# A change to a kernel

A Trainium2 kernel in raw Bass. Each change is traced through the code before it is run; then its result is given, and at the end why.

## The inputs

From the reference program:

~~~python
D_MODEL = 1024
BATCH = 1
SEQ = 512
DEPTH = 2
GRID_W = 64
CTX_LEN = 256
N_MIXERS = 2
EXPAND = 2
D_BRANCH = EXPAND * D_MODEL
FNET_GROUPS = 8
FNET_GROUP_DIM = D_BRANCH // FNET_GROUPS
RET_QK_DIM = 256
RET_HEADS = D_MODEL // RET_QK_DIM
RET_V_DIM = D_BRANCH // RET_HEADS
RET_CHUNK = 128
RET_IN_DIM = 2 * RET_HEADS * RET_QK_DIM + 2 * D_BRANCH
ROPE_BASE = 10000.0
EPS = 1e-6
N_FNET_LAYERS = (DEPTH + 1) // 2
N_RET_LAYERS = DEPTH // 2
kernel_name = 'hybrid_fnet_retention_dit_trunk'
_drawn_inputs = setup_inputs
def setup_inputs(seed: int = 0) -> dict:
    key = jax.random.key(seed)
    ks = jax.random.split(key, 16)
    f32 = jnp.float32
    nrm = lambda k, s: jax.random.normal(k, s, f32)
    return {
        'x': nrm(ks[0], (BATCH, SEQ, D_MODEL)),
        'c': nrm(ks[1], (BATCH, D_MODEL)),
        'ctx': nrm(ks[2], (BATCH, CTX_LEN, D_MODEL)),
        'c_ctx': nrm(ks[3], (D_MODEL,)),
        'norm_g': 1.0 + 0.02 * nrm(ks[4], (DEPTH, D_MODEL)),
        'ada_w': nrm(ks[5], (DEPTH, D_MODEL, 3 * D_MODEL)) * (0.5 * D_MODEL ** -0.5),
        'ada_b': 0.01 * nrm(ks[6], (DEPTH, 3 * D_MODEL)),
        'fnet_w_in': nrm(ks[7], (N_FNET_LAYERS, D_MODEL, 2 * D_BRANCH)) * D_MODEL ** -0.5,
        'fnet_w_out': nrm(ks[8], (N_FNET_LAYERS, D_BRANCH, D_MODEL)) * D_BRANCH ** -0.5,
        'ret_w_in': nrm(ks[9], (N_RET_LAYERS, D_MODEL, RET_IN_DIM)) * D_MODEL ** -0.5,
        'ret_w_out': nrm(ks[10], (N_RET_LAYERS, D_BRANCH, D_MODEL)) * D_BRANCH ** -0.5,
        'ret_decay': (-5.0 - jnp.arange(RET_HEADS, dtype=f32))[None, None, :]
                     + 0.1 * nrm(ks[11], (N_RET_LAYERS, 2, RET_HEADS)),
        'final_g': 1.0 + 0.02 * nrm(ks[12], (D_MODEL,)),
    }
def setup_inputs(seed=0):
    import zlib
    import numpy as np
    out = dict(_drawn_inputs(seed))
    spreads = {}
    factors = {'norm_g': 6.865, 'ada_b': 4.977, 'final_g': 2.888}
    for name, (base, spread) in spreads.items():
        noise = np.random.default_rng([zlib.crc32(name.encode()), seed]).standard_normal(out[name].shape)
        drawn = base * np.exp(spread * noise) if base else spread * noise
        out[name] = __import__('jax').numpy.asarray(drawn.astype(out[name].dtype))
    for name, factor in factors.items():
        out[name] = (out[name] * factor).astype(out[name].dtype)
    return out
~~~

## The kernel

This version passes the check below. Parts that the changes do not touch are left out, as marked.

~~~python
from contextlib import ExitStack
import numpy as np
import concourse.bass as bass
from concourse import mybir
F32 = mybir.dt.float32
F32R = mybir.dt.float32r
I32 = mybir.dt.int32
ALU = mybir.AluOpType
ACT = mybir.ActivationFunctionType
P = 128
D = 1024
KT = D // P
LAT, CTX = 512, 256
TOK = LAT + CTX
TT = TOK // P
DB = 2048
FT = DB // P
GROUPS, GDIM = 8, 256
HEADS, QK, DV = 4, 256, 512
# ... lines 20 to 30 left out
SLOT_Z = SLOT_U + 2 * GROUPS
Z_PER = 6
SLOT_OUT0 = SLOT_Z + Z_PER * GROUPS
SLOT_HEAD = SLOT_OUT0 + 2 * KT
# ... lines 35 to 43 left out
DOTS = 4 * GROUPS
RING_OUT0, RING_HEAD, RING_OUT1 = SLOT_OUT0 - DOTS, SLOT_HEAD - DOTS, SLOT_OUT1 - DOTS
# ... lines 46 to 48 left out
DONE0 = 4
# ... lines 50 to 59 left out
    _, bufs, first, before = PHASES[phase]
# ... lines 61 to 104 left out
def build(nc, x_lat, x_ctx, x_rows, small_in, cond_in, decay_in, stream, tables_in, middle_in,
          middle_w_in, rope_in, out):
    ctx = ExitStack()
    with ctx:
        def sb(name, shape, dt=F32):
            return ctx.enter_context(nc.sbuf_tensor(name, shape, dt))
        def sem(name):
            return ctx.enter_context(nc.semaphore(name))
# ... lines 113 to 117 left out
        gate = sb("gate", [P, FT * TOK])
# ... lines 119 to 125 left out
        mod1 = sb("mod1", [P, 32, 2])
        amul = sb("amul", [P, 2, KT, 2])
        fmul = sb("fmul", [P, KT, 2])
        dc = sb("dc", [P, KT, 2])
        ones = sb("ones", [P, P])
        ident = sb("ident", [P, P])
        eps = sb("eps", [P, 1])
# ... lines 133 to 135 left out
        banks = ctx.enter_context(nc.psum_tensor("banks", [P, 8 * 512], F32))
        def bank(b, n=512, off=0, parts=P):
            return banks[0:parts, 512 * b + off:512 * b + off + n]
        def f32(ap):
            return ap.bitcast(F32)
        def one(ap, i):
            return ap[:, bass.ds(i, 1), :].rearrange("p a n -> p (a n)")
        h_hi = hreg[:, 0:KT * TOK].rearrange("p (k t) -> p k t", k=KT)
        h_lo = hreg[:, KT * TOK:2 * KT * TOK].rearrange("p (k t) -> p k t", k=KT)
        xl, xc = xreg[:, 0:KT * LAT], xreg[:, KT * LAT:KT * TOK]
        TAIL = 8192
        sq_t = gate[:, TAIL:TAIL + 2 * TOK].rearrange("p (b n) -> p b n", b=2)
        cos_t = gate[:, TAIL + 1536:TAIL + 2048]
        sin_t = gate[:, TAIL + 2048:TAIL + 2560]
        acc_t = gate[:, TAIL + 2560:TAIL + 2560 + TOK]
# ... lines 151 to 156 stand in the diff
            return kk if kk < 12 else kk - 12
        cond_rows = gate[:, 9216:9216 + 2 * D].rearrange("p (v n) -> p v n", v=2)
        gate1 = gate[:, 0:FT * LAT].rearrange("p (f t) -> p f t", f=FT)
        x3 = xl.rearrange("p (k t) -> p k t", k=KT)
        xc3 = xc.rearrange("p (k t) -> p k t", k=KT)
        x_tok = gate[:, 0:TT * D].rearrange("p (t n) -> p t n", t=TT)
        folded = gate[:, TT * D:TT * D + 3 * D].rearrange("p (i n) -> p i n", i=3)
        hf = [[hreg[:, (2 * part + kind) * KT * NF:(2 * part + kind + 1) * KT * NF].rearrange(
            "p (k n) -> p k n", k=KT) for kind in range(2)] for part in range(2)]
        hf_pair = [hreg[:, 2 * part * KT * NF:2 * (part + 1) * KT * NF].rearrange(
            "p (i k n) -> p i k n", i=2, k=KT) for part in range(2)]
        diag = gate[:, TT * D + P:TT * D + P + TOK]
        rstd0 = gate[:, TT * D + P + TOK:TT * D + P + 2 * TOK]
# ... lines 170 to 207 left out
        def g0(kk, part):
            r = wreg if kk < 8 else hreg
            o = (kk % 8) * 2 * TOK + part * TOK
            return r[:, o:o + TOK]
# ... lines 212 to 245 left out
        hi_done, split_done, slot_done = sem("hi_done"), sem("split_done"), sem("slot_done")
# ... lines 247 to 265 left out
        x_normed, h_made = sem("x_normed"), sem("h_made")
        hhi_done, hlo_done = sem("h_hi_done"), sem("h_lo_done")
        q_copied, ds_done = sem("q_copied"), sem("ds_done")
        nyq_vec = sem("nyq_vec")
        z_done, gated = sem("z_done"), sem("gated")
        ghi, glo = sem("g_hi_done"), sem("g_lo_done")
        x1_done, sq_done, acc_done = sem("x1_done"), sem("sq_done"), sem("acc_done")
        scaled, sum_sq_done = sem("x_scaled"), sem("sum_sq_done")
# ... lines 274 to 279 stand in the diff
        warm, pool_step = sem("root_table_loaded"), sem("gpsimd_step")
        step, rest_done, ln_done = sem("vector_step"), sem("rest_done"), sem("ln_done")
        turned, summed = sem("turned"), sem("turn_summed")
        qkhi, qklo = sem("qk_hi_done"), sem("qk_lo_done")
        z1_done, vhi, vlo = sem("z1_done"), sem("v_hi_done"), sem("v_lo_done")
        dist_set, expo_done, exp_done = sem("dist_set"), sem("expo_done"), sem("exp_done")
        strip_done = sem("strip_done")
# ... lines 287 to 295 left out
        def _(sp):
# ... lines 297 to 302 left out
            def used(t):
                if START[t] == "P":
                    sp.wait_ge(ada_used, START[:t].count("P") + 1)
                else:
                    sp.wait_ge(early_dot, 2 * START[:t].count("D") + 2)
# ... lines 308 to 355 left out
            for h in range(2):
                c = slice(LAT // 2 * h, LAT // 2 * (h + 1))
                for a, b in ((POOL_TILES, 6), (6, KT)):
                    sp.wait_ge(out_vec, (KT - POOL_TILES) * h + b - POOL_TILES)
                    sp.dma_start(out[a:b].rearrange("m p t -> p m t")[:, :, c],
                                 x3[:, a:b, c]).then_inc(s_out, 16)
                    if h == 0 and b == 6:
                        sp.wait_ge(out_pool, POOL_TILES)
                        sp.dma_start(out[0:POOL_TILES].rearrange("m p t -> p m t")[:, :, c],
                                     tmp_t[:, 0:POOL_TILES, c]).then_inc(s_out, 16)
            sp.wait_ge(s_out, 16 * 6)
        @block.gpsimd
        def _(pool):
            steps = [0]
            def link(instruction):
                steps[0] += 1
                instruction.then_inc(pool_step, 1)
                pool.wait_ge(pool_step, steps[0])
            def decay_first():
# ... lines 375 to 393 left out
                pool.tensor_scalar(d[7], d[3], -1.0, 1.0, ALU.mult, ALU.add).then_inc(rest_done, 1)
# ... lines 395 to 413 left out
            pool.memset(ones[:, :], 1.0).then_inc(ones_set, 1)
            pool.memset(mid_rows_f, 0.0).then_inc(mid_zero, 1)
            pool.memset(ident[:, :], 0.0).then_inc(ident_set, 1)
# ... lines 417 to 431 left out
            def fold_sum(n):
# ... lines 433 to 436 left out
                pool.tensor_tensor(fold[:, n % 2, 0:512], raw[:, buf, 0:512], raw[:, buf, 512:1024],
                                   ALU.add).then_inc(sum_done, 1)
# ... lines 439 to 446 left out
            for part in range(2):
                pool.memset(f32(mid_s[part]), 0.0).then_inc(mid_zero, 1)
# ... lines 449 to 457 left out
            for k in range(KT):
                pool.tensor_tensor(tmp_t[:, k, :], tmp_t[:, k, :], rstd0, ALU.mult).then_inc(x_normed, 1)
# ... lines 460 to 507 left out
            def norm_head(h):
                for i in range(1, 4):
# ... lines 510 to 512 left out
                    pool.tensor_tensor(head_rstd, head_rstd, p_f[:, i % 2, :],
                                       ALU.add).then_inc(oacc, 1)
# ... lines 515 to 519 left out
            def head(h, first):
                if not first:
                    norm_head(h - 1)
                def sums(n):
# ... lines 524 to 526 left out
                    pool.tensor_tensor(turn[2], turn[2], turn[3], ALU.add).then_inc(summed, 1)
# ... lines 528 to 540 left out
            for h in range(2):
                c = slice(LAT // 2 * h, LAT // 2 * (h + 1))
                pool.wait_ge(rstd_done, 3 + h)
# ... lines 544 to 548 left out
        def _(act):
            def hi(phase, n, r, i=0, per=0, halves=(0, 1)):
                buf, landed = raw_at(phase, n)
                act.wait_ge(s_raw[buf], raw_step(phase, per) * i + landed if per else landed)
                for a in halves:
                    c = slice(a * SLOT // 2, (a + 1) * SLOT // 2)
                    act.wait_ge(slot_done, 2 * r + (a + 1 - 4 + DONE0))
                    act.activation(ring[:, n % 2, 0, c], raw[:, buf, c], ACT.Copy).then_inc(hi_done, 1)
            def fold_hi(n):
                t = SLOT_U + n
                for a in range(2):
                    c = slice(a * SLOT // 2, (a + 1) * SLOT // 2)
                    act.wait_ge((sum_done, diff_done)[a], n + 1)
                    act.wait_ge(slot_done, 2 * t + (a + 1 - 4 + DONE0))
                    act.activation(ring[:, n % 2, 0, c], fold[:, n % 2, c], ACT.Copy).then_inc(hi_done, 1)
# ... lines 564 to 567 left out
            act.activation(small[:, 0:1], eps[:, :], ACT.Sqrt).then_inc(warm, 1)
            act.sem_inc(hi_done, 2 * SLOT_U)
            def x_root(t):
# ... lines 571 to 574 left out
                act.activation(tok_rstd[:, t:t + 1], tok_ss[:, t:t + 1], ACT.Sqrt, scale=1.0 / D,
                               bias=eps[:, :]).then_inc(tok_root, 1)
            def x_hi(i):
                for half, src in ((0, folded[:, i, :]), (1, x_tok[:, 2 * i + 1, :])):
                    act.wait_ge(pair_done, 2 * i + half + 1)
                    act.activation(xs[2 * i + half][:, 0, :], src, ACT.Copy).then_inc(xs_hi, 1)
# ... lines 581 to 583 left out
            act.activation(x_tok[:, 0, :], x_tok[:, 0, :], ACT.Copy,
                           scale=tok_rstd[:, 0:1]).then_inc(xa_done, 1)
# ... lines 586 to 591 left out
            act.activation(x_tok[:, 4, :], x_tok[:, 4, :], ACT.Copy,
                           scale=tok_rstd[:, 4:5]).then_inc(xa_done, 1)
# ... lines 594 to 599 left out
            for k in range(KT):
                act.wait_ge(dft_done, k + 1)
                b = 2 * (k % 3)
                src = banks[:, 512 * b:512 * b + 1024].rearrange("p (i n) -> p i n", i=2)
                for v, a, o, n in HF_PARTS:
                    act.activation(hf_pair[0][:, :, k, a:a + n], src[:, :, o:o + n], ACT.Copy,
                                   scale=fmul[:, k, v:v + 1]).then_inc(hf_hi, 1)
# ... lines 607 to 610 left out
            act.activation(feat[0], xreg[:, 0:FEAT_COLS], ACT.Copy).then_inc(feat_hi, 1)
            act.wait_ge(s_mid, 32)
            act.activation(mid_rows, mid_rows_f, ACT.Copy).then_inc(mid_hi, 1)
            act.activation(mid_w[0], mid_w_f, ACT.Copy).then_inc(mid_hi, 1)
            def u_hi(g):
                act.wait_ge(slot_done, 2 * (SLOT_U + 2 * g + 1) + 2 + DONE0)
                if g >= 2:
                    act.wait_ge(f_done, g - 1)
                for kind in range(2):
                    act.activation(u_s[g % 2][0][:, kind, :], bank(2 * (g % 2) + kind, NF),
                                   ACT.Copy).then_inc(u_hi_done, 1)
            def copy_q(g):
                act.wait_ge(f_done, g + 1)
                act.wait_ge(ds_done, 2 * g + 2)
                act.activation(q_f, bank(5, NF), ACT.Copy).then_inc(q_copied, 1)
            act.sem_inc(z_done, 8)
            act.wait_ge(rest_done, 1)
            act.activation(dk[:, 7, :], dk[:, 7, :], ACT.Ln).then_inc(ln_done, 1)
            for g in range(GROUPS):
# ... lines 630 to 639 left out
                if g == 0:
                    act.wait_ge(mid_mm, 1)
                    act.activation(mid_s[0][0:GROUPS, :], bank(7, NF, parts=GROUPS),
                                   ACT.Copy).then_inc(mid_s_hi, 1)
                    act.wait_ge(rstd_row_mm, 1)
                    act.activation(rstd0, banks[:, 4 * 512:4 * 512 + TOK], ACT.Copy).then_inc(rstd_row, 1)
            act.wait_ge(slot_done, 2 * SLOT_Z + DONE0)
            for k in range(KT):
                act.wait_ge(h_made, 2 * k + 2)
                act.activation(h_hi[:, k, :], tmp_t[:, k, :], ACT.Copy).then_inc(hhi_done, 1)
# ... lines 650 to 654 left out
            def g_hi(kk):
                act.wait_ge(gated, 8 * (kk // 2) + 8)
                act.activation(g0(kk, 0), gate0[:, gate0_at(kk), :], ACT.Copy).then_inc(ghi, 1)
            def gates(jj, q, split=None, first=False, last=False):
                j = 2 * jj + q
                if split is not None:
                    act.wait_ge(gated, 8 * split + 8)
                    for half in range(2):
                        act.activation(g0_hi_at(2 * split + half), one(gate0, 2 * split + half),
                                       ACT.Copy).then_inc(ghi, 1)
# ... lines 665 to 672 left out
                for half in range(2):
                    for a, b, src in ((0, LAT, bank(3 * q + half)),
                                      (LAT, TOK, bank(7 if first else 3 * q + 2, CTX, CTX * half))):
                        kk = 2 * j + half if split is not None else gate0_at(2 * j + half)
                        act.activation(one(gate0[:, :, a:b], kk), src, ACT.Silu).then_inc(z_done, 1)
            gates(0, 0, first=True)
            gates(0, 1)
            with act.Fori(1, 3) as jj:
                gates(jj, 0, 2 * jj - 2)
                gates(jj, 1, 2 * jj - 1)
            gates(3, 0)
            gates(3, 1, last=True)
            for kk in range(8, 14):
                g_hi(kk)
            hi("out0", 2, RING_OUT0 + 2)
            hi("out0", 3, RING_OUT0 + 3)
            g_hi(14)
# ... lines 690 to 702 stand in the diff
            x1_tile(1, 1)
            with act.Fori(1, 3) as jj:
                for q in range(2):
                    hi("out0", 4 + 2 * q + 2 - 4, 4 * jj + (RING_OUT0 + 2 * q + 2), jj, 4)
                    hi("out0", 4 + 2 * q + 3 - 4, 4 * jj + (RING_OUT0 + 2 * q + 3), jj, 4)
                    x1_tile(2 * jj + q, q)
            hi("out0", 14, RING_OUT0 + 14)
# ... lines 710 to 722 stand in the diff
                else:
# ... lines 724 to 735 stand in the diff
                    if i == 3:
                        act.wait_ge(oacc, 3 * h + 1)
                    dst = head_rstd if i == 0 else p_f[:, i % 2, :]
                    act.activation(dst, bank(2 + i), ACT.Square).then_inc(osq, 1)
            def o_root(h):
                act.wait_ge(oss, h + 1)
                act.activation(head_rstd, bank(6), ACT.Sqrt, scale=1.0 / DV,
                               bias=eps[:, :]).then_inc(oroot, 1)
            def g1_hi(kk):
# ... lines 745 to 748 left out
                act.activation(g1(kk, 0), gate1[:, kk, :], ACT.Copy).then_inc(ghi, 1)
            def head(h, first=False, last=False):
                def used(s):
                    if last and s + 2 >= HEAD_PER:
                        hi("out1", s + 2 - HEAD_PER, RING_OUT1 + s + 2 - HEAD_PER)
                    else:
                        hi("head", s + 2, HEAD_PER * h + (RING_HEAD + s + 2), h, HEAD_PER)
                def turned_hi(n, dst):
                    for i in range(2):
                        act.wait_ge(summed, 4 * h + 2 * n + i + 1)
                        act.activation(dst[:, i, 0:LAT], turn[2 * i],
                                       ACT.Copy).then_inc(qkhi, 1)
                def silu(i, b):
                    act.activation(one(gate1, 4 * h + i), bank(b), ACT.Silu).then_inc(z1_done, 1)
                used(0)
# ... lines 764 to 772 stand in the diff
                used(5)
                act.activation(k_s[0][:, 0, LAT:TOK], bank(3, CTX), ACT.Copy).then_inc(qkhi, 1)
                act.activation(k_s[0][:, 1, LAT:TOK], bank(5, CTX), ACT.Copy).then_inc(qkhi, 1)
                turned_hi(1, k_s[0])
                used(6)
                silu(2, 7)
                used(7)
                act.wait_ge(expo_done, 5 * h + 2)
# ... lines 781 to 787 left out
                for t in range(TT):
                    act.activation(v_s[0][:, t, :], bank(V_BANK[t]), ACT.Copy).then_inc(vhi, 1)
                if last:
                    act.wait_ge(ogated, 12)
                for t in range(TT):
# ... lines 793 to 798 left out
                    act.activation(p_s[0][:, t % 2, :], p_f[:, t % 2, :],
                                   ACT.Copy).then_inc(phi, 1)
# ... lines 801 to 809 left out
            act.activation(dk[:, 1, 0:1], eps[:, :], ACT.Sqrt).then_inc(warm, 1)
# ... lines 811 to 820 left out
            def x2_sq(m, q):
                act.wait_ge(x1_done, m + (2 * KT + 1 + 4))
                act.wait_ge(acc_done, m + (2 * KT + 4))
                act.activation(sq_t[:, q, 0:LAT], one(x3, m), ACT.Square).then_inc(sq_done, 1)
# ... lines 825 to 834 left out
            for m in range(POOL_TILES):
                act.activation(tmp_t[:, m, 0:LAT], x3[:, m, :], ACT.Copy,
                               scale=g_final[:, m:m + 1]).then_inc(gained, 1)
            act.activation(dk[:, 1, 0:1], eps[:, :], ACT.Sqrt).then_inc(warm, 1)
            act.wait_ge(acc_done, 7 + (2 * KT + 4))
            for h in range(2):
                c = slice(LAT // 2 * h, LAT // 2 * (h + 1))
                act.wait_ge(x2_half, h + 1)
                act.activation(sq_t[:, 1, c], x3[:, KT - 1, c], ACT.Square).then_inc(sq_half, 1)
                act.wait_ge(sum_sq_done, 3 + h)
                src = bank(0, 2) if h == 0 else banks[:, 6 * 512:8 * 512].rearrange(
                    "p (b n) -> p b n", b=2)[:, :, 0]
                act.activation(tok_rms[:, 2 * h:2 * h + 2], src, ACT.Sqrt, scale=1.0 / D,
                               bias=eps[:, :]).then_inc(end_root, 1)
                act.wait_ge(rows_spread, 2 * h + 2)
                act.activation(rstd_t[:, c], bank(3 + 2 * h, LAT // 2), ACT.Copy).then_inc(rstd_done, 1)
            c = slice(LAT // 2, LAT)
            act.wait_ge(out_pool, 2 * POOL_TILES)
            act.dma_start(out[0:POOL_TILES].rearrange("m p t -> p m t")[:, :, c],
                          tmp_t[:, 0:POOL_TILES, c]).then_inc(s_out, 16)
        @block.vector
        def _(dve):
            steps = [0]
            def link(instruction):
                steps[0] += 1
                instruction.then_inc(step, 1)
                dve.wait_ge(step, steps[0])
            def lo(phase, n, r, halves=(0, 1)):
                buf = raw_at(phase, n)[0]
                for a in halves:
                    c = slice(a * SLOT // 2, (a + 1) * SLOT // 2)
                    dve.wait_ge(hi_done, 2 * r + (a + 1))
                    dve.tensor_tensor(ring[:, n % 2, 1, c], raw[:, buf, c],
                                      f32(ring[:, n % 2, 0, c]), ALU.subtract).then_inc(split_done, 1)
# ... lines 869 to 886 left out
            def ada_dot(n, part, used, i=0, per=0):
                buf, landed = raw_at("z", n)
                dve.wait_ge(s_raw[buf], raw_step("z", per) * i + landed if per else landed)
                for v in range(2):
                    dve.wait_ge(split_done, 2 * used + (v + SPLIT0))
                    dve.tensor_tensor_reduce(out=dot_out, in0=raw[:, buf, :], in1=cond_rows[:, v, :],
                                             scale=1.0, scalar=0.0, op0=ALU.mult, op1=ALU.add,
                                             accum_out=dots[:, part, v:v + 1]).then_inc(split_done, 1)
# ... lines 895 to 905 left out
            def multiplier(layer, scale):
                g = g_norm[layer].unsqueeze(2).to_broadcast([P, KT, 2])
                link(dve.tensor_scalar(scale, scale, 1.0, 0.0, ALU.add, ALU.add))
                dve.tensor_tensor(amul[:, layer, :, :], scale, g, ALU.mult).then_inc(mods, 1)
            dve.sem_inc(split_done, 2 * SLOT_U + SPLIT0)
            dve.sem_inc(ds_done, 2)
            dve.sem_inc(x1_done, 4)
            dve.sem_inc(acc_done, 3)
            dve.memset(eps[:, :], EPS).then_inc(eps_set, 1)
            dve.memset(mod_t[:, :, :], 0.0).then_inc(mod_zero, 1)
            def x_rstd(t):
                dve.wait_ge(tok_root, t + 1)
                dve.reciprocal(tok_rstd[:, t:t + 1], tok_rstd[:, t:t + 1]).then_inc(tok_rstd_done, 1)
            def x_fold(i):
# ... lines 920 to 930 left out
                dve.scalar_tensor_tensor(out=folded[:, i, :], in0=b, scalar=r, in1=a, op0=ALU.mult,
                                         op1=ALU.add).then_inc(pair_done, 1)
# ... lines 933 to 940 left out
            def early(t):
                src, s_landed, landed = ada_slot(t)
# ... lines 943 to 945 left out
                for v in range(2):
                    dve.wait_ge(early_dot, 2 * d + v)
                    dve.tensor_tensor_reduce(out=dot_out, in0=src, in1=cond_rows[:, v, :],
                                             scale=1.0, scalar=0.0, op0=ALU.mult, op1=ALU.add,
# ... lines 950 to 969 left out
            def transform_lo(k):
                dve.wait_ge(hf_hi, 2 * k + 2)
                b = 2 * (k % 3)
                src = banks[:, 512 * b:512 * b + 1024].rearrange("p (i n) -> p i n", i=2)
                dve.tensor_copy(dc[:, k, :], src[:, 0, 0:NB + 1:NB]).then_inc(row_shift, 1)
# ... lines 975 to 1012 left out
            dve.reciprocal(dk[:, 4, :], dk[:, 4, :]).then_inc(rest_done, 1)
# ... lines 1014 to 1051 left out
            for k in range(KT):
                dve.wait_ge(hhi_done, k + 1)
                dve.tensor_tensor(h_lo[:, k, :], tmp_t[:, k, :], f32(h_hi[:, k, :]),
                                  ALU.subtract).then_inc(hlo_done, 1)
# ... lines 1056 to 1060 left out
            def gates(jj, q, split=None, first=False, last=False):
# ... lines 1062 to 1069 left out
                if first:
                    sum_diff(GROUPS - 1)
                    dve.wait_ge(f_done, GROUPS)
                    dve.tensor_copy(nyq_p, bank(6, NF, parts=GROUPS)).then_inc(nyq_vec, 1)
# ... lines 1074 to 1106 left out
            columns(mod1[:, :, :], 16, 4 * KT, ((0, KT, bias0[:, 16:24]), (KT, 4 * KT, bias1)))
            multiplier(1, mod1[:, 2 * KT:3 * KT, :])
            g_lo(14)
            g_lo(15)
            lo("out0", 4, RING_OUT0 + 4)
            lo("out0", 5, RING_OUT0 + 5)
            dve.wait_ge(glo, FT)
            dve.memset(acc_t, 0.0).then_inc(acc_done, 1)
            dve.wait_ge(s_xl2, 16)
            dve.wait_ge(s_xc2, 16)
            def x1_tile(m, banks_lc, used):
                dve.wait_ge(slot_done, 2 * used + (2 + DONE0))
                for v, x in enumerate((x3, xc3)):
# ... lines 1120 to 1131 stand in the diff
                x1_squares(m, m)
            with dve.Fori(1, 3) as jj:
                for q in range(2):
                    lo("out0", 2 * q + 2, 4 * jj + (RING_OUT0 + 2 * q + 2))
                    lo("out0", 2 * q + 3, 4 * jj + (RING_OUT0 + 2 * q + 3))
# ... lines 1137 to 1158 stand in the diff
                dve.scalar_tensor_tensor(out=h_lo[:, k, a:b], in0=tmp_t[:, k, a:b],
                                         scalar=mod1[:, 8 + k, v:v + 1], in1=f32(h_hi[:, k, a:b]),
                                         op0=ALU.add, op1=ALU.subtract).then_inc(hlo_done, 1)
# ... lines 1162 to 1174 stand in the diff
            def o_norm(h, first, end):
                dve.wait_ge(orstd, h + 1)
                for i in range(first, end):
                    if i >= 2:
                        dve.wait_ge(ogated, 4 * h + i - 1)
                    dve.tensor_tensor(p_f[:, i % 2, :], bank(2 + i), head_rstd,
                                      ALU.mult).then_inc(onorm, 1)
            def last_products():
                dve.wait_ge(z1_done, 4 * HEADS)
                for i in range(4):
                    dve.wait_ge(osq, 4 * (HEADS - 1) + i + 1)
                    g = gate1[:, FT - 4 + i, :]
                    dve.tensor_tensor(g, bank(2 + i), g, ALU.mult).then_inc(onorm, 1)
            def last_norm():
                dve.wait_ge(orstd, HEADS)
                for i in (1, 3):
                    dve.wait_ge(onorm, FT - 3 + i)
                    g = gate1[:, FT - 4 + i, :]
                    dve.tensor_tensor(g, g, head_rstd, ALU.mult).then_inc(vec_gated, 1)
            def g1_lo(kk):
                dve.wait_ge(ghi, FT + kk + 1)
                dve.tensor_tensor(g1(kk, 1), gate1[:, kk, :], f32(g1(kk, 0)),
                                  ALU.subtract).then_inc(glo, 1)
            def head(h, first=False, last=False):
                lf, nlb = dk[:, 9, bass.ds(h, 1)], dk[:, 8, bass.ds(h + 4, 1)]
                def used(s):
                    if last and s + 2 >= HEAD_PER:
                        lo("out1", s + 2 - HEAD_PER, RING_OUT1 + s + 2 - HEAD_PER)
                    else:
                        lo("head", s + 2, HEAD_PER * h + (RING_HEAD + s + 2))
                def turns(n, a, b):
                    for dst, src, w in ((0, a, cos_t), (1, b, sin_t), (2, a, sin_t), (3, b, cos_t)):
                        dve.tensor_tensor(turn[dst], bank(src), w, ALU.mult).then_inc(turned, 1)
                def part_lo(n, dst, src):
                    dve.wait_ge(qkhi, 6 * h + n)
                    dve.tensor_tensor(dst[1], src, f32(dst[0]), ALU.subtract).then_inc(qklo, 1)
                def both(t, i, a, b):
                    return t[0][:, i, a:b], t[1][:, i, a:b]
                used(0)
                if not first:
# ... lines 1215 to 1221 stand in the diff
                if not first:
                    o_norm(h - 1, 2, 4)
                used(2)
                used(3)
                used(4)
                used(5)
                part_lo(3, both(k_s, 0, LAT, TOK), bank(3, CTX))
                dve.wait_ge(qklo, 6 * h + 2)
                turns(1, 2, 4)
                part_lo(4, both(k_s, 1, LAT, TOK), bank(5, CTX))
# ... lines 1232 to 1241 left out
                dve.tensor_tensor(strip_ctx, strip_ctx, dexp[:, 0:640],
                                  ALU.add).then_inc(strip_done, 1)
# ... lines 1244 to 1247 left out
                dve.tensor_tensor(strip_lat, strip_lat, dexp, ALU.add).then_inc(expo_done, 1)
                used(8)
                dve.wait_ge(exp_done, 3 * h + 3)
                dve.scalar_tensor_tensor(out=strip_lat, in0=dist[:, 0:896], scalar=0.0, in1=strip_lat,
                                         op0=ALU.is_equal, op1=ALU.add).then_inc(strip_done, 1)
# ... lines 1253 to 1300 left out
            dve.wait_ge(ogated, FT - 2)
            dve.wait_ge(vec_gated, 2)
            dve.memset(acc_t[:, 0:LAT], 0.0).then_inc(acc_done, 1)
            def x2_tile(m, b, used):
                dve.wait_ge(slot_done, 2 * used + (2 + DONE0))
                dve.scalar_tensor_tensor(out=one(x3, m), in0=bank(b),
                                         scalar=one(mod1[:, :, 0:1], m + 24), in1=one(x3, m),
                                         op0=ALU.mult, op1=ALU.add).then_inc(x1_done, 1)
            def x2_squares(m, q):
                dve.wait_ge(sq_done, m + (2 * KT + 1))
                dve.wait_ge(acc_done, m + (2 * KT + 5))
                dve.tensor_tensor(acc_t[:, 0:LAT], acc_t[:, 0:LAT], sq_t[:, q, 0:LAT],
                                  ALU.add).then_inc(acc_done, 1)
# ... lines 1314 to 1329 left out
            def last_x2(h):
                c = half(h)
                dve.scalar_tensor_tensor(out=x3[:, KT - 1, c], in0=bank((6, 4)[h], LAT // 2),
                                         scalar=mod1[:, 24 + KT - 1, 0:1], in1=x3[:, KT - 1, c],
                                         op0=ALU.mult, op1=ALU.add).then_inc(x2_half, 1)
# ... lines 1335 to 1351 left out
            dve.wait_ge(acc_done, KT - 1 + (2 * KT + 5))
            dve.tensor_tensor(acc_t[:, half(0)], acc_t[:, half(0)], sq_t[:, 1, half(0)],
                              ALU.add).then_inc(acc_half, 1)
            dve.wait_ge(glo, 2 * FT)
# ... lines 1356 to 1358 left out
            dve.wait_ge(slot_done, 2 * RING_END + DONE0)
# ... lines 1360 to 1367 left out
        def _(pe):
            def mm3(out, left, right, start, stop):
                pe.matmul(out, left[0], right[0], start=start, stop=False)
                pe.matmul(out, left[0], right[1], start=False, stop=False)
                return pe.matmul(out, left[1], right[0], start=False, stop=stop)
            def split(t, half):
                pe.wait_ge(split_done, 2 * t + (half + 1 + SPLIT0))
            def part_of(par, col, n=P):
                return tuple(ring[:, par, part, col:col + n] for part in range(2))
            def h_part(k, a, b):
                return h_hi[:, k, a:b], h_lo[:, k, a:b]
            def project(par, t, chunks):
                for half in range(2):
# ... lines 1381 to 1384 left out
                    last.then_inc(slot_done, 1)
            def group_ends(shared, i, tile):
                return (not shared or i == 0 or tile == 0), (not shared or i == 0 or tile == 1)
            def project_pair(t, chunks, ready=None, between=None, shared=False, apart=1):
                for k in range(KT):
                    if k % 2 == 0:
                        split(t + k // 4 * apart, k // 2 % 2)
                    if ready is not None:
                        pe.wait_ge(hlo_done, ready + k + 1)
# ... lines 1394 to 1398 left out
                    if k % 2:
                        last.then_inc(slot_done, 1)
                    if k == KT // 2 and between is not None:
                        between()
            def both_chunks(lat, ctx_out):
                return (0, LAT, lat), (LAT, TOK, ctx_out)
            def ada_tile(t, o):
                src, s_landed, landed = ada_slot(t)
# ... lines 1407 to 1439 left out
            pe.sem_inc(slot_done, 2 * SLOT_U + DONE0)
# ... lines 1441 to 1451 left out
            def project_u(g):
                if g >= 2:
                    pe.wait_ge(u_lo_done, 2 * g - 2)
                for s in range(2):
                    if g == 0:
                        pe.wait_ge(shift_done, s + 1)
                    for kind in range(2):
# ... lines 1459 to 1464 left out
                        last.then_inc(slot_done, 1)
# ... lines 1466 to 1506 left out
            def gates(jj, q, first=False):
# ... lines 1508 to 1511 left out
                project_pair(t, [both_chunks(bank(lat[i]), bank(ctx_out, CTX, CTX * i))
                                 for i in range(2)], 0 if first else None,
                             between=(lambda: features(GROUPS - 1)) if first else None,
# ... lines 1515 to 1522 left out
            def out_pair(t, chunks, g, ready, between=None, shared=False):
                for kk in range(FT):
# ... lines 1525 to 1533 left out
                    if kk % 2:
                        last.then_inc(slot_done, 1)
                    if kk == 3 and between is not None:
                        between()
            def out_tile(t, chunks, g):
                for kk in range(FT):
                    if kk % 4 == 0:
                        split(t + kk // 8, kk // 4 % 2)
                    for a, b, o in chunks:
                        last = mm3(o, part_of(kk // 8, P * (kk % 8)),
                                   (g(kk, 0)[:, a:b], g(kk, 1)[:, a:b]), kk == 0, kk == FT - 1)
                    if kk % 4 == 3:
                        last.then_inc(slot_done, 1)
            pe.wait_ge(z_done, 4 * GROUPS + 4)
            out_pair(SLOT_OUT0, [both_chunks(bank(i), bank(2, CTX, CTX * i)) for i in range(2)],
                     g0, 0, shared=True)
# ... lines 1550 to 1565 stand in the diff
            def head(h, first=False):
                at = lambda s: HEAD_PER * h + (SLOT_HEAD + s)
                def lat(s, b):
                    project(s % 2, at(s), ((0, LAT, bank(b)),))
# ... lines 1570 to 1577 stand in the diff
                    pe.wait_ge(pf_done, 6 * h)
                    lat_pair(0, 0, 1, between=lambda: o_sum(h - 1))
                    pe.wait_ge(oroot, h)
                lat_pair(2, 7, 6)
                if first:
                    pe.wait_ge(hlo_done, 3 * KT)
                else:
                    pe.wait_ge(onorm, 4 * h)
                project_pair(at(4), [both_chunks(bank(2), bank(3, CTX)),
                                     both_chunks(bank(4), bank(5, CTX))])
# ... lines 1588 to 1591 left out
                for s in range(7, 11):
                    for i in range(2):
# ... lines 1594 to 1598 left out
                        last.then_inc(slot_done, 1)
# ... lines 1600 to 1628 left out
            with pe.Fori(1, HEADS) as h:
                head(h)
# ... lines 1631 to 1633 left out
            out_pair(SLOT_OUT1, [((0, LAT, bank(i)),) for i in range(2)], g1, FT,
                     between=lambda: o_sum(HEADS - 1))
            pe.wait_ge(oroot, HEADS)
            for q in range(2):
                out_tile(SLOT_OUT1 + 4 + 2 * q, ((0, LAT, bank(7 - q)),), g1)
            with pe.Fori(2, 3) as jj:
                for q in range(2):
                    pe.wait_ge(x1_done, 2 * jj + (q + 2 * KT + 3))
                    out_tile(4 * jj + (SLOT_OUT1 + 2 * q), ((0, LAT, bank(7 - q)),), g1)
# ... lines 1643 to 1653 stand in the diff
                    for t in range(2):
                        last = pe.matmul(out[:, P * t:P * t + P], ones[:, :], spread[:, 2 * h + t, :],
                                         start=True, stop=True)
                    last.then_inc(rows_spread, 1)
            t, squares7 = SLOT_OUT1 + 14, sq_t[:, 1, 0:LAT]
            for h, o in enumerate((bank(6, LAT // 2), bank(4, LAT // 2))):
                for kk in range(FT):
                    if h == 0 and kk % 4 == 0:
                        split(t + kk // 8, kk // 4 % 2)
                    c = slice(LAT // 2 * h, LAT // 2 * (h + 1))
                    last = mm3(o, part_of(kk // 8, P * (kk % 8)), (g1(kk, 0)[:, c], g1(kk, 1)[:, c]),
                               kk == 0, kk == FT - 1)
                    if h == 1 and kk % 4 == 3:
                        last.then_inc(slot_done, 1)
                    if h == 1 and kk == 5:
# ... lines 1669 to 1671 left out
                        last.then_inc(sum_sq_done, 1)
# ... lines 1673 to 1679 left out
            token_sum(bank(7, 1), 3, (acc_t, squares7)).then_inc(sum_sq_done, 1)
# ... lines 1681 to 1686 left out
def pairs(w, rows, cols):
    part = w[rows][:, cols]
# ... lines 1689 to 1696 left out
        first = fnet_in[:, GDIM * g:GDIM * g + P]
# ... lines 1698 to 1702 left out
        layer, first = c // 6, 512 * (c % 6)
# ... lines 1704 to 1708 left out
        slots.append(mtile(ada_w[0], cols) if START[t] == "P" else ada_w[0][:, cols].T)
# ... lines 1710 to 1780 left out
~~~

## The check

Each version is built for the chip and then run in the instruction-level simulator with its race detector on. The run must end, and the outputs must be finite and agree with the reference within bounds. A version can fail by a data race, a semaphore race, a deadlock, NaN or inf, wrong values, a read of memory that it has not written, or a refusal by the build. The simulator fills memory that was never written with NaN and refuses most reads of bytes that still belong to an earlier tile. The race detector takes semaphore waits and drains, with what follows from them, as order. Queue order serves between TensorE's matmuls and transposes, except in the row-tile case below; on another engine it does not order a compute instruction's write after an earlier compute instruction's read, whatever the distance. It also counts as data races, when nothing orders them, two engines on one PSUM bank and 32-partition quadrant, reads included; two matmuls from different row tiles of one tiling mode into one bank and quadrant; and two Pool instructions in which different Q7 cores both read or both write the same 16 partitions, the cores being counted from each operand's start partition. A wait on an engine's compute instruction covers its earlier compute instructions. Most reads of SBUF or PSUM bytes last written under another tensor's name are refused, padding included.

## Change 1, to the kernel above

~~~diff
--- before.py
+++ after.py
@@ -151,6 +151,7 @@
         rstd_t = gate[:, TAIL + 3328:TAIL + 3328 + TOK]
         spread = gate[:, 6144:6144 + LAT].rearrange("p (t n) -> p t n", t=4)
         tok_rms = small[:, 0:4]
+        last_sq = sq_t[:, 1, 0:LAT]
         tmp_t = gate[:, 0:KT * TOK].rearrange("p (k t) -> p k t", k=KT)
         gate0 = gate[:, :].rearrange("p (f t) -> p f t", f=FT)
         def gate0_at(kk):
@@ -274,6 +275,7 @@
         root_done, rstd_done = sem("root_done"), sem("rstd_done")
         spread_done, rows_spread = sem("spread_done"), sem("rows_spread")
         last_half, end_root = sem("last_tile_half"), sem("end_root")
+        last_lat, lat_spread, lat_rows = sem("last_tile_latents"), sem("lat_spread"), sem("lat_rows")
         x2_half, sq_half, acc_half = sem("x2_half"), sem("sq_half"), sem("acc_half")
         t_vec, t_pool = sem("t_vec"), sem("t_pool")
         vec_gated = sem("o_gated_by_vector")
@@ -690,13 +692,16 @@
             g_hi(15)
             hi("out0", 4, RING_OUT0 + 4)
             hi("out0", 5, RING_OUT0 + 5)
+            def x1_part(m, q, v):
+                a, b, x = ((0, LAT, x3), (LAT, TOK, xc3))[v]
+                act.wait_ge(x1_done, 2 * m + (v + 1 + 4))
+                act.wait_ge(acc_done, 2 * m + (v + 1))
+                act.activation(sq_t[:, q, a:b], one(x, m), ACT.Square).then_inc(sq_done, 1)
+                act.activation(one(tmp_t[:, :, a:b], m), one(x, m), ACT.Copy,
+                               scale=one(amul[:, 1, :, v:v + 1], m)).then_inc(scaled, 1)
             def x1_tile(m, q):
-                for v, (a, b, x) in enumerate(((0, LAT, x3), (LAT, TOK, xc3))):
-                    act.wait_ge(x1_done, 2 * m + (v + 1 + 4))
-                    act.wait_ge(acc_done, 2 * m + (v + 1))
-                    act.activation(sq_t[:, q, a:b], one(x, m), ACT.Square).then_inc(sq_done, 1)
-                    act.activation(one(tmp_t[:, :, a:b], m), one(x, m), ACT.Copy,
-                                   scale=one(amul[:, 1, :, v:v + 1], m)).then_inc(scaled, 1)
+                x1_part(m, q, 0)
+                x1_part(m, q, 1)
             act.wait_ge(mods, 2)
             act.wait_ge(glo, FT)
             x1_tile(0, 0)
@@ -710,13 +715,13 @@
             hi("out0", 15, RING_OUT0 + 15)
             x1_tile(6, 0)
             act.activation(dk[:, 1, 0:1], eps[:, :], ACT.Sqrt).then_inc(warm, 1)
+            x1_part(KT - 1, 1, 0)
+            act.wait_ge(sum_sq_done, 1)
+            act.activation(tok_rms, bank(0, 4), ACT.Sqrt, scale=1.0 / D,
+                           bias=eps[:, :]).then_inc(root_done, 1)
             hi("head", 0, RING_HEAD)
-            hi("head", 1, RING_HEAD + 1)
-            x1_tile(7, 1)
-            def root(n, a, b):
-                act.wait_ge(sum_sq_done, n + 1)
-                act.activation(rstd_t[:, a:b], banks[:, a:b], ACT.Sqrt, scale=1.0 / D,
-                               bias=eps[:, :]).then_inc(root_done, 1)
+            act.wait_ge(lat_rows, 2)
+            act.activation(rstd_t[:, 0:LAT], bank(7), ACT.Copy).then_inc(rstd_done, 1)
             def h1_hi(k, v, a, b):
                 if v == 0 and k not in (2, 5):
                     act.wait_ge(t_vec, [0, 1, 3, 4, 6, 7].index(k) + 1)
@@ -724,12 +729,15 @@
                     act.wait_ge(t_pool, (2, 5).index(k) + 1 if v == 0 else k + 3)
                 act.activation(h_hi[:, k, a:b], tmp_t[:, k, a:b], ACT.Identity,
                                bias=mod1[:, 8 + k, v:v + 1]).then_inc(hhi_done, 1)
-            root(0, 0, LAT)
-            root(1, LAT, TOK)
             for k in range(KT):
                 h1_hi(k, 0, 0, LAT)
-            for k in range(KT):
-                h1_hi(k, 1, LAT, TOK)
+                if k == 1:
+                    hi("head", 1, RING_HEAD + 1)
+                    x1_part(KT - 1, 1, 1)
+                if k == KT - 2:
+                    act.wait_ge(sum_sq_done, 2)
+                    act.activation(rstd_t[:, LAT:TOK], bank(5, CTX), ACT.Sqrt, scale=1.0 / D,
+                                   bias=eps[:, :]).then_inc(root_done, 1)
             def o_squares(h):
                 for i in range(4):
                     act.wait_ge(pv_done, 6 * h + 6)
@@ -764,9 +772,14 @@
                 if not first:
                     o_root(h - 1)
                 used(1)
+                if first:
+                    for k in range(KT):
+                        h1_hi(k, 1, LAT, TOK)
                 turned_hi(0, q_s[0])
                 used(2)
                 used(3)
+                if first:
+                    act.wait_ge(hlo_done, 3 * KT)
                 silu(0, 7)
                 silu(1, 6)
                 used(4)
@@ -1120,12 +1133,15 @@
                     dve.scalar_tensor_tensor(out=one(x, m), in0=banks_lc[v],
                                              scalar=one(mod1[:, :, v:v + 1], m), in1=one(x, m),
                                              op0=ALU.mult, op1=ALU.add).then_inc(x1_done, 1)
+            def x1_square(m, q, v):
+                a, b = ((0, LAT), (LAT, TOK))[v]
+                dve.wait_ge(sq_done, 2 * m + (v + 1))
+                dve.wait_ge(acc_done, 2 * m + (v + 3))
+                dve.tensor_tensor(acc_t[:, a:b], acc_t[:, a:b], sq_t[:, q, a:b],
+                                  ALU.add).then_inc(acc_done, 1)
             def x1_squares(m, q):
-                for v, (a, b) in enumerate(((0, LAT), (LAT, TOK))):
-                    dve.wait_ge(sq_done, 2 * m + (v + 1))
-                    dve.wait_ge(acc_done, 2 * m + (v + 3))
-                    dve.tensor_tensor(acc_t[:, a:b], acc_t[:, a:b], sq_t[:, q, a:b],
-                                      ALU.add).then_inc(acc_done, 1)
+                x1_square(m, q, 0)
+                x1_square(m, q, 1)
             for m in range(2):
                 x1_tile(m, (bank(m), bank(2, CTX, CTX * m)), RING_OUT0 + 3)
             for m in range(2):
@@ -1137,22 +1153,30 @@
                     x1_tile(2 * jj + q, (bank(3 + 2 * q), bank(4 + 2 * q, CTX)),
                             4 * jj + (RING_OUT0 + 2 * q + 1))
                     x1_squares(2 * jj + q, q)
-            for q in range(2):
-                if q == 0:
-                    lo("out0", 14, RING_OUT0 + 14)
-                    lo("out0", 15, RING_OUT0 + 15)
-                else:
-                    lo("head", 0, RING_HEAD)
-                x1_tile(6 + q, (bank(3 + 2 * q), bank(4 + 2 * q, CTX)), RING_OUT0 + 13 + 2 * q)
-                x1_squares(6 + q, q)
-            lo("head", 1, RING_HEAD + 1)
+            lo("out0", 14, RING_OUT0 + 14)
+            lo("out0", 15, RING_OUT0 + 15)
+            x1_tile(6, (bank(3), bank(4, CTX)), RING_OUT0 + 13)
+            x1_squares(6, 0)
+            def last_x1(v):
+                x, src = ((x3, bank(5)), (xc3, bank(6, CTX)))[v]
+                dve.scalar_tensor_tensor(out=x[:, KT - 1, :], in0=src, scalar=mod1[:, KT - 1, v:v + 1],
+                                         in1=x[:, KT - 1, :], op0=ALU.mult,
+                                         op1=ALU.add).then_inc(x1_done, 1)
+            dve.wait_ge(last_lat, 1)
+            last_x1(0)
+            dve.wait_ge(acc_done, 2 * KT + 2)
+            dve.sem_inc(acc_done, 1)
             dve.wait_ge(root_done, 1)
-            dve.reciprocal(rstd_t[:, 0:LAT], rstd_t[:, 0:LAT]).then_inc(rstd_done, 1)
-            dve.wait_ge(rstd_done, 1)
+            link(dve.reciprocal(tok_rms, tok_rms))
+            dve.tensor_tensor(spread, ident[:, :].unsqueeze(1).to_broadcast([P, 4, P]),
+                              tok_rms.unsqueeze(2).to_broadcast([P, 4, P]),
+                              ALU.mult).then_inc(lat_spread, 1)
+            lo("head", 0, RING_HEAD)
+            dve.wait_ge(lat_rows, 1)
             def h1_norm(k):
                 if k < KT and k not in (2, 5):
                     dve.wait_ge(scaled, 2 * k + 1)
-                    dve.tensor_tensor(tmp_t[:, k, 0:LAT], tmp_t[:, k, 0:LAT], rstd_t[:, 0:LAT],
+                    dve.tensor_tensor(tmp_t[:, k, 0:LAT], tmp_t[:, k, 0:LAT], bank(2),
                                       ALU.mult).then_inc(t_vec, 1)
             def h1_low(k, v, a, b):
                 dve.wait_ge(hhi_done, KT * (v + 1) + k + 1)
@@ -1162,13 +1186,17 @@
             h1_norm(0)
             h1_norm(1)
             for k in range(KT):
-                if k == 1:
-                    dve.wait_ge(root_done, 2)
-                    dve.reciprocal(rstd_t[:, LAT:TOK], rstd_t[:, LAT:TOK]).then_inc(rstd_done, 1)
                 h1_norm(k + 2)
                 h1_low(k, 0, 0, LAT)
-            for k in range(KT):
-                h1_low(k, 1, LAT, TOK)
+                if k == 1:
+                    dve.wait_ge(slot_done, 2 * (RING_OUT0 + 15) + (2 + DONE0))
+                    last_x1(1)
+                if k == 2:
+                    lo("head", 1, RING_HEAD + 1)
+                if k == 3:
+                    x1_square(KT - 1, 1, 1)
+            dve.wait_ge(root_done, 2)
+            dve.reciprocal(rstd_t[:, LAT:TOK], rstd_t[:, LAT:TOK]).then_inc(rstd_done, 1)
             def o_rstd(h):
                 dve.wait_ge(oroot, h + 1)
                 dve.reciprocal(head_rstd, head_rstd).then_inc(orstd, 1)
@@ -1215,7 +1243,10 @@
                     o_rstd(h - 1)
                 used(1)
                 turns(0, 0, 1)
-                if not first:
+                if first:
+                    for k in range(KT):
+                        h1_low(k, 1, LAT, TOK)
+                else:
                     o_norm(h - 1, 0, 2)
                 part_lo(1, both(q_s, 0, 0, LAT), turn[0])
                 part_lo(2, both(q_s, 1, 0, LAT), turn[2])
@@ -1550,16 +1581,47 @@
             pe.wait_ge(z_done, 4 * GROUPS + 8)
             for q in range(2):
                 out_tile(SLOT_OUT0 + 4 + 2 * q, both_chunks(bank(3 + 2 * q), bank(4 + 2 * q, CTX)), g0)
-            with pe.Fori(2, 4) as jj:
+            with pe.Fori(2, 3) as jj:
                 for q in range(2):
                     pe.wait_ge(x1_done, 4 * jj + (2 * q + 2))
                     out_tile(4 * jj + (SLOT_OUT0 + 2 * q),
                              both_chunks(bank(3 + 2 * q), bank(4 + 2 * q, CTX)), g0)
-            pe.wait_ge(acc_done, 2 * KT + 3)
-            pe.matmul(bank(0), ones[:, :], acc_t[:, 0:LAT], start=True, stop=True).then_inc(sum_sq_done, 1)
-            pe.wait_ge(acc_done, 2 * KT + 4)
-            pe.matmul(bank(1, CTX), ones[:, :], acc_t[:, LAT:TOK], start=True,
-                      stop=True).then_inc(sum_sq_done, 1)
+            pe.wait_ge(x1_done, 4 * 3 + 2)
+            out_tile(SLOT_OUT0 + 12, both_chunks(bank(3), bank(4, CTX)), g0)
+            pe.wait_ge(x1_done, 4 * 3 + 4)
+            def token_sum(o, t, parts):
+                for part in parts:
+                    last = pe.matmul(o, part[:, P * t:P * t + P], ones[:, 0:1],
+                                     start=part is parts[0], stop=part is parts[-1])
+                return last
+            t = SLOT_OUT0 + 14
+            for a, b, o in both_chunks(bank(5), bank(6, CTX)):
+                for kk in range(FT):
+                    if a == 0 and kk % 4 == 0:
+                        split(t + kk // 8, kk // 4 % 2)
+                    last = mm3(o, part_of(kk // 8, P * (kk % 8)), (g0(kk, 0)[:, a:b], g0(kk, 1)[:, a:b]),
+                               kk == 0, kk == FT - 1)
+                    if a and kk % 4 == 3:
+                        last.then_inc(slot_done, 1)
+                    if a and kk == 4:
+                        pe.wait_ge(acc_done, 2 * KT + 1)
+                        pe.wait_ge(sq_done, 2 * KT - 1)
+                        for i in range(4):
+                            last = token_sum(bank(0, 1, i), i, (acc_t, last_sq))
+                        last.then_inc(sum_sq_done, 1)
+                    if a and kk == 10:
+                        pe.wait_ge(lat_spread, 1)
+                        for out in (bank(2), bank(7)):
+                            for i in range(4):
+                                last = pe.matmul(out[:, P * i:P * i + P], ones[:, :], spread[:, i, :],
+                                                 start=True, stop=True)
+                            last.then_inc(lat_rows, 1)
+                if a == 0:
+                    last.then_inc(last_lat, 1)
+            def ctx_sum():
+                pe.wait_ge(acc_done, 2 * KT + 4)
+                pe.matmul(bank(5, CTX), ones[:, :], acc_t[:, LAT:TOK], start=True,
+                          stop=True).then_inc(sum_sq_done, 1)
             def o_sum(h):
                 pe.wait_ge(oacc, 3 * h + 3)
                 pe.matmul(bank(6), ones[:, :], head_rstd, start=True, stop=True).then_inc(oss, 1)
@@ -1570,8 +1632,9 @@
                 def lat_pair(s, b0, b1, ready=None, between=None):
                     project_pair(at(s), [((0, LAT, bank(b0)),), ((0, LAT, bank(b1)),)], ready, between)
                 if first:
-                    pe.wait_ge(root_done, 2)
-                    lat_pair(0, 0, 1, KT)
+                    pe.wait_ge(root_done, 1)
+                    lat_pair(0, 0, 1, KT, between=ctx_sum)
+                    pe.wait_ge(rstd_done, 1)
                 else:
                     pe.wait_ge(vlo, 6 * h)
                     pe.wait_ge(z1_done, 4 * h)
@@ -1643,11 +1706,6 @@
             pe.wait_ge(x1_done, 2 * 3 + (2 * KT + 3))
             out_tile(SLOT_OUT1 + 12, ((0, LAT, bank(7)),), g1)
             pe.wait_ge(x1_done, 2 * 3 + (1 + 2 * KT + 3))
-            def token_sum(o, t, parts):
-                for part in parts:
-                    last = pe.matmul(o, part[:, P * t:P * t + P], ones[:, 0:1],
-                                     start=part is parts[0], stop=part is parts[-1])
-                return last
             def token_rows(h):
                 pe.wait_ge(spread_done, h + 1)
                 for out in (bank(1 + h), bank(3 + 2 * h)):
~~~

### Trace

1. Hunks, in order.
- Alias `last_sq = sq_t[:, 1, 0:LAT]`; semaphores `last_lat`, `lat_spread`, `lat_rows`.
- ScalarE: `x1_tile` is cut into `x1_part`; latents of tile 7 come first, `tok_rms` is rooted from bank 0, and rstd rows are copied from bank 7. Context of tile 7 moves into the `h1_hi` loop, context `h1_hi` into `head`, with a new `hlo_done` wait.
- VectorE: `x1_square`, `last_x1`, `sem_inc(acc_done, 1)`, reciprocal and `spread`; `h1_norm` reads bank 2; context work is moved.
- TensorE: the last out0 tile has latent and context passes (banks 5, 6), with token sums (bank 0) and row spreads (banks 2, 7) inside; `ctx_sum` uses bank 5; head waits change; `token_sum` moves up.

2. `acc_done`. `sem_inc` 3 plus the memset gives 4. Square (m,v) brings it to 2m+v+5: (0,0) 5, (5,1) 16, (6,0) 17, (6,1) 18. VectorE waits for 18 = `2 * KT + 2`, then `sem_inc` gives 19. Square (7,1) waits for 18 and gives 20, what `ctx_sum` asks (`2 * KT + 4`). The x2 memset gives 21 = `2 * KT + 5`, as `x2_squares` expects. Could the bare increment meet a wait early? TensorE's 17 is reached by (6,0), and the increment follows the wait for 18. No.

3. `x1_done`, `sq_done`. Base 4, tile 6 ends at 18, `last_x1(0)` 19, `last_x1(1)` 20. ScalarE part (7,0) waits 2*7+1+4 = 19, part (7,1) waits 20. `sq_done` is 15 after (7,0), TensorE's `2 * KT - 1`, and 16 after (7,1). The TensorE tile waits are 12 and 10 at jj=2 with q=1 and 0, then 14 for tile 6 (banks 3, 4 free after tile 4) and 16 for tile 7 (banks 5, 6 free after tile 5). All agree.

4. Last out0 tile. The latent pass (`a == 0`) makes every split wait, including slots 14 and 15. VectorE's `lo` for both precedes `x1_tile(6)`; ScalarE's `hi` 15 needs only slot 13. The pass ends in `last_lat`. The context pass gives `slot_done` at kk = 3, 7, 11, 15, four increments as `out_tile` gave. `last` is replaced by the token sum only after kk=4, and again at kk=10, neither of them a multiple-of-four end.

5. Does the sum at kk=4 hang? It needs `acc_done` 17 and `sq_done` 15; the latter needs `last_x1(0)`, which needs `last_lat`, already issued. At kk=10 `lat_spread` needs ScalarE's root, after `sum_sq_done` 1. `hi("head", 0)` comes after that root and waits for the kk=3 and kk=7 increments. No circle.

6. Token sum values. `acc_t` latents hold tiles 0 to 6 at 17; `last_sq` adds tile 7. The output is column i of bank 0, one row per token. Each column's `start=True` clears bits over bank 0, but finished columns keep their data (the Trainium skill's "PSUM — Partial Sum Buffer"). The open group in bank 6 is another bank. Root, reciprocal (linked), then ident times `tok_rms` in [P,4,128], then ones times that, gives 1/rms of token 128i+n on every partition.

7. Is `h1_hi` latent writing over `g0` still being read? `g0(kk >= 8)` sits in `hreg` at 1536(kk-8)+768·part; `h_hi` and `h_lo` use the same 768-column pitch. Context reads take columns 512:768 of each block, latent writes take 0:512. Latent reads ended before `lat_rows`. For k=0: writes hreg 0:512, reads 512:768. Disjoint. Context writes follow `rstd_done` 2, after the whole context pass.

8. Banks.
- Bank 0: `tok_rms` read, TensorE waits `root_done` 1 before the head.
- Bank 5: read by `last_x1(0)`; `ctx_sum` waits `acc_done` 20, later on VectorE. Its own reader, the ScalarE root, precedes `hlo_done` 24, which guards `project_pair(at(4))`.
- Bank 6: `last_x1(1)` waits 2*(RING_OUT0+15)+6, slot 15 complete; rewriting by `lat_pair(2, 7, 6)` comes after `ctx_sum`.
- Bank 7: the ScalarE copy gives `rstd_done` 1, which TensorE waits for before `lat_pair(2, 7, 6)`.
- Bank 2: `h1_norm` reads end before `hlo_done` 24. Earlier readers of 7 are covered by `z_done` 40 = 8+32.

9. The interleave, by hand. VectorE: norm 0, 1; low 0; norm 3, low 1, `last_x1(1)` (20). ScalarE: hi 0, hi 1, `hi("head", 1)`, part (7,1) on 20, then hi 2 on `t_pool` 1. VectorE: low 2, `lo("head", 1)`, low 3, square (7,1) (20), low 4. TensorE k=4 needs slot head 1's split and `hlo_done` 13, both there, then `ctx_sum`. ScalarE waits for `sum_sq_done` 2 only after hi 6, which needs norm 6, issued in VectorE's k=4. After the root, hi 7; norm 7 was issued at k=5 with `scaled` 15. No cycle. If the hidden Pool lines awaited all 16 `scaled`, part (7,1) precedes hi 2, so that also clears.

10. Head 0. ScalarE's two `used` calls need TensorE's first pair, which needs latents only. VectorE's `turns` reads banks 0 and 1 after `lo` of slot 3, which implies slot 1 done. Context lows follow; TensorE's `lat_pair(2, 7, 6)` needs slots 2 and 3 only. `silu` 0 and 1 write gate 0:1024, over `tmp_t[:, 0]` and part of tile 1; the added `hlo_done` 3*KT = 24 closes this.

11. Reused bytes. `spread` is gate 6144:6656, just past `tmp_t` (6144) and below `sq_t` (8192); old `gate0` readers ended at `glo` FT. `tok_rms` is `small[:, 0:4]`, now written mid-kernel: which input lives there is in left-out lines, as is the placement of `turn`, now written before the context normalisation ends. No printed line shows an overlap with live data. The visible uses of `g_norm` and of the mod1 biases precede `mods` 2.

12. `rstd_done`: ScalarE gives 1; VectorE gives 2 after `root_done` 2, which is later on ScalarE, so the order is fixed; the end still starts at 3. `hhi_done` and `hlo_done` keep latents, then contexts.

13. Forecast: no printed fault. The riskiest new access is the latent `h_hi` write during the context pass, closed by the shared 768 pitch with `last_lat` and `lat_rows`. What remains is the hidden layout of `small` and `turn`. A pass is expected.

Verdict before the run: it passes the check (chance of passing: 80 in 100).

### Result

The version passed the check. It also gave the right result on a Trainium2 chip.

## Why change 1 passed

A near version failed with a data race:

~~~text
RaceCondition: Single-core race (core 0)
WRITE(gate) without proper synchronization with prior op READ(gate) which is DVE instruction #465, but this WRITE is only synchronized with DVE instructions through #464.
[cut]
~~~

From that version to this one:

~~~diff
--- before.py
+++ after.py
@@ -779,4 +779,6 @@
                 used(2)
                 used(3)
+                if first:
+                    act.wait_ge(hlo_done, 3 * KT)
                 silu(0, 7)
                 silu(1, 6)
~~~

The weakest place is `silu(1, 6)` in head 0. It writes `gate1` tile 1, gate columns 512:1024. `tmp_t[:, 0, LAT:TOK]` is columns 512:768, which VectorE's context `h1_low` still reads.

The earlier kernel ran those reads before `turns(0, 0, 1)`. ScalarE's wait on `summed` in `turned_hi(0, q_s[0])` therefore covered them, through `turned` and the Pool sums. The change puts them after `turns`, so `summed` covers VectorE only up to the turns. On TensorE the first pair waits on `hlo_done` for the latent lows (9 to 16), and only `project_pair(at(4))` waits for the context lows (24); `lat_pair(2, 7, 6)`, which feeds the silus, runs before that wait.

The near version lacked `act.wait_ge(hlo_done, 3 * KT)`. Its message has a gate write ordered through VectorE #464 but not #465, a read of gate. Likely #464 is the last turn, #465 the first context `h1_low`, and the write `silu(1, 6)`; the message does not name them.

The count is 8 for layer 0, 8 latent and 8 context lows, 24 = `3 * KT`, so the wait covers every context read. It cannot hang: ScalarE issues the context `h1_hi` calls first.

The rule, that a write on another engine needs a semaphore after an earlier read, comes from the stated check and the message.

The trace in hindsight. The forecast was right. Step 10 decided it: `silu` 0 and 1 over `tmp_t`, closed by `hlo_done` 24. Two of its phrases are false. "needs latents only": the first pair contains `between=ctx_sum`, which waits for `acc_done` 20, the context square. "needs slots 2 and 3 only": `pe.wait_ge(rstd_done, 1)` also stands before `lat_pair(2, 7, 6)`. Neither hides a cycle.

Step 10 did not say that moving the lows behind `turns` removed the cover by `summed`. Step 11 rested on left-out lines for `small` and `turn`; the pass leaves no reported overlap there, and step 9's unseen Pool waits did not hang.

To carry over. When reads move past the instruction whose semaphore let another engine reuse their buffer, recount what that wait still covers, with the column ranges of both views, and look for a new wait that reaches the last moved read.
